# A change to a kernel

A Trainium2 kernel in raw Bass. Each change is traced through the code before it is run; then its result is given, and at the end why.

## The inputs

From the reference program:

~~~python
D_MODEL = 1024
BATCH = 1
SEQ = 1024
DEPTH = 2
HEAD_DIM = 64
Q_HEADS = 8
KV_HEADS = 2
GROUP = Q_HEADS // KV_HEADS
ATTN_WIDTH = Q_HEADS * HEAD_DIM
KV_WIDTH = KV_HEADS * HEAD_DIM
WINDOW = 128
BLOCK = 128
POOL_WIDTH = D_MODEL - ATTN_WIDTH
POOL_WINDOWS = (2, 4, 8, 16)
POOL_GROUPS = len(POOL_WINDOWS)
POOL_GC = POOL_WIDTH // POOL_GROUPS
EVEN_IN = ATTN_WIDTH + 2 * KV_WIDTH + ATTN_WIDTH + POOL_WIDTH + POOL_WIDTH
EVEN_MIX = ATTN_WIDTH + POOL_WIDTH
CONV_WIDTH = D_MODEL
CONV_K = 31
ODD_IN = 3 * CONV_WIDTH
EPS = 1e-6
NEG = -1e30
N_EVEN = (DEPTH + 1) // 2
N_ODD = DEPTH // 2
DEPTH_2 = 1
N_META = 16
D_MIX = D_MODEL
D_ATTN = D_MIX // 2
N_ATTN_HEADS = D_ATTN // HEAD_DIM
D_CONV = D_MIX - D_ATTN
N_CONV_GROUPS = D_CONV // HEAD_DIM
CONV_WIDTH_2 = 3
D_FF = 4 * D_MODEL
Q_BLOCK = 128
EPS_2 = 1e-5
NEG_INF = -1e30
D_IN_PROJ = 3 * D_ATTN + N_ATTN_HEADS + 3 * D_CONV
_drawn_inputs = setup_inputs
def setup_inputs(seed=0):
    out = dict(first_inputs(seed))
    for name, value in second_inputs(seed + 1).items():
        if name != "x":
            out[name + "_2"] = value
    return out
def setup_inputs(seed=0):
    import zlib
    import numpy as np
    out = dict(_drawn_inputs(seed))
    spreads = {}
    factors = {'a_sinks': 3.003,
     'c_ln_b': 3.596,
     'norm_mix_g_2': 3.249,
     'out_norm_g_2': 40.784,
     'norm_mlp_g_2': 12.432,
     'final_norm_g_2': 19.163}
    for name, (base, spread) in spreads.items():
        noise = np.random.default_rng([zlib.crc32(name.encode()), seed]).standard_normal(out[name].shape)
        drawn = base * np.exp(spread * noise) if base else spread * noise
        out[name] = __import__('jax').numpy.asarray(drawn.astype(out[name].dtype))
    for name, factor in factors.items():
        out[name] = (out[name] * factor).astype(out[name].dtype)
    return out
~~~

## The kernel

This version passes the check below. Parts that the changes do not touch are left out, as marked.

~~~python
from contextlib import ExitStack
import concourse.bass as bass
from concourse import mybir
ALU = mybir.AluOpType
ACT = mybir.ActivationFunctionType
AX = mybir.AxisListType
F32 = mybir.dt.float32
F32R = mybir.dt.float32r
BF16 = mybir.dt.bfloat16
I32 = mybir.dt.int32
P = 128
S = 1024
D = 1024
KD = D // P
NB = S // P
HALF = 512
HD = 64
HEADS = 8
GROUP = 4
META = 16
# ... lines 21 to 23 left out
DF = 4 * D
# ... lines 25 to 36 left out
FG = 4
NG = DF // (FG * P)
# ... lines 39 to 74 left out
REST = [*range(C_IN2 + 8, C_IN2 + 17), *range(C_IN2 + 21, C_IN2 + 25)]
# ... lines 76 to 82 left out
NP = NG * FG // 2
WORDER += [FF1[0], FF1[2]]
P_END = len(WORDER)
EARLY = ((0, 1), (1, 1), (0, 2), (1, 2))
PRODUCTS = list(EARLY) + [(n, q) for n in range(2) for q in (5, 6, 7, 4, 3)]
PRODUCTS += [(n, q) for n in range(2, NP) for q in (1, 5, 6, 7, 2, 4, 3)]
MADE = {product: i + 1 for i, product in enumerate(PRODUCTS)}
U2, U3, C22, R22, C11, R11, C21, R21, C12, R12 = range(10)
TAKEN = [(0, t) for t in (U2, U3, C22, R22, C11, R11, C21, R21)] + [(1, C11), (1, R11), (0, C12), (0, R12)]
TAKEN += [(1, t) for t in (U2, U3, C22, R22, C21, R21, C12, R12)]
TAKEN += [(n, t) for n in range(2, NP) for t in (U2, U3, C22, R22, R11, C21, R21, C12, R12)]
TOOK = {taken: i + 1 for i, taken in enumerate(TAKEN)}
SQUARED = [(0, R22), (0, R11), (0, R21), (1, R11), (0, R12)] + [(1, t) for t in (R22, R21, R12)]
SQUARED += [(n, t) for n in range(2, NP) for t in (R22, R11, R21, R12)]
QUARTER = {R11: 0, R12: 1, R21: 2, R22: 3}
SUMS = [(1, 0), (1, 1), (1, 2), (1, 3), (3, 0), (3, 1), (3, 2), (3, 3)] + [(4, k) for k in range(4)]
HIGHS = [(0, 0)] + [o for k in range(1, 5) for o in ((0, k), (1, k - 1))] + [(0, k) for k in range(5, KD)]
HIGHS += [(i, part) for i in (3, 2, 4) for part in range(2)]
# ... lines 101 to 107 stand in the diff
JOBS += [(n, g, 1) for g in GLU_ORDER[:5] for n in (N_B, N_A)]
JOBS += [(N_G, g, 0) for g in range(KD)]
JOBS += [((N_A, N_B)[n], g, 1) for g, n in LAST_GLU]
JOBS += [(OUT1, k, 0) for k in range(KD)]
# ... lines 112 to 116 left out
JOB = {job: n for n, job in enumerate(JOBS)}
# ... lines 118 to 124 left out
USE = {C_IN0 + n: USE0 + i for i, n in enumerate(ORDER0)}
USE.update({c: USE0 + 18 + n for n, c in enumerate(REST)})
USE.update({C_OUT2 + n: USE0 + 18 + len(REST) + n for n in range(KD)})
USE_MLP = USE0 + 18 + len(REST) + KD
# ... lines 129 to 131 left out
NW = 3
N_PRE0, N_MLP = range(2)
# ... lines 134 to 140 left out
class Signal:
# ... lines 142 to 144 left out
    def by(self, ins):
        self.n += 1
        ins.then_inc(self.sem, 1)
# ... lines 148 to 153 left out
def build(nc, x, meta, weights, gains, taps, pool_w, pool_scale, conv_w, b_f, sinks, final_g, out):
    with ExitStack() as ctx:
        top = [-(-nc.sbuf_base // 64) * 64]
# ... lines 157 to 163 left out
        def at(name, shape, offset, dt=F32):
            return nc.alloc_sbuf_tensor_at(name, shape, dt, offset=offset)
        o_x = top[0]
        X = fixed("X", [P, KD, S])
        o_xh = top[0]
        o_xl = o_xh + KD * L * 4
        XHM = fixed("XHM", [P, KD, L], F32R)
        XLM = fixed("XLM", [P, KD, L], F32R)
        XH, XL = XHM[:, :, META:], XLM[:, :, META:]
        o_wl = top[0]
        WRAW = fixed("WRAW", [P, NW, D])
        WL = at("WL", [P, NW, D], o_wl, F32R)
        WH = fixed("WH", [P, NW, D], F32R)
        o_rb = top[0] + 4 * META
        RBM = fixed("RBM", [P, L])
        RB = RBM[:, META:]
        IDENT = fixed("IDENT", [P, P])
        GROUPS = fixed("GROUPS", [P, P])
# ... lines 182 to 187 stand in the diff
        CONVW = fixed("CONVW", [P, 4, 3])
        BF = fixed("BF", [8, 1])
        SINKS = fixed("SINKS", [P, HEADS])
        EPS = fixed("EPS", [P, 2])
        o_dist = top[0]
        DIST = fixed("DIST", [P, 2 * P])
        INVC = fixed("INVC", [P, 16])
        o_rt = top[0]
# ... lines 196 to 198 left out
        area = top[0]
        assert area + 75904 <= nc.sbuf_usable_end, (area, nc.sbuf_usable_end)
        XTOK = at("XTOK", [P, NB, D], area)
# ... lines 202 to 217 left out
        TAPW = at("TAPW", [P, KD, TAPS], area + 74688)
# ... lines 219 to 253 left out
        XSH = at("XSH", [P, 4, HALF], o_xh, F32R)
        XSL = at("XSL", [P, 4, HALF], o_xh + 8192, F32R)
        XKH = at("XKH", [P, 4, S], o_xh + 16384, F32R)
        XKL = at("XKL", [P, 4, S], o_xh + 32768, F32R)
        o_t = {1: (area + 49920, area + 58112), 2: (area, area + 8192), 3: (area + 66304, area + 16384),
               4: (o_xh + 49152, o_xh + 57344)}
# ... lines 260 to 262 left out
        STAGE = at("STAGE", [P, 4, HALF], area + 24576)
        o_set = (area + 32768, o_x + 8192)
        WS = [at(f"WS{e}", [P, 4, HALF], o_set[e]) for e in range(2)]
        WSL = [at(f"WSL{e}", [P, 4, HALF], o_set[e], F32R) for e in range(2)]
        WSH = [at(f"WSH{e}", [P, 4, HALF], o_set[e] + 8192, F32R) for e in range(2)]
# ... lines 268 to 284 stand in the diff
        def mix_bank(g):
            return bank((2, 0, 2, 4)[g], 2)
        def out_slot(b):
            return PS[:, (b % 4) * S:(b % 4 + 1) * S]
        def slot0(c):
            return PS[:, (c % 3) * S:(c % 3 + 1) * S]
        def bank(b, n=1):
            return PS[:, b * HALF:(b + n) * HALF]
        def sem(name):
            return ctx.enter_context(nc.semaphore(name))
        x_in = [sem(f"x_in{b}") for b in range(NB)]
# ... lines 296 to 300 left out
        w_ready = sem("w_ready")
        consts = sem("consts")
        psum_full = sem("psum_full")
        evacuated = sem("evacuated")
        x_hi = sem("x_hi")
        x_split = sem("x_split")
        squared = sem("squared")
# ... lines 308 to 397 left out
        t_sum = sem("t_sum")
        sa_in = [sem("s3_in0"), sem("s3_in1")]
        s4_in = [sem("s4_in0"), sem("s4_in1")]
        ff_sum = sem("ff_sum")
        ws_hi = sem("ws_hi")
        ws_ready = sem("ws_ready")
        ff_made = sem("ff_made")
        ff_took = sem("ff_took")
        ff_copied = sem("ff_copied")
        a_hi = sem("a_hi")
        a_split = sem("a_split")
        o_ready = sem("o_ready")
        stored = [sem(f"stored{n}") for n in range(4)]
        block = ctx.enter_context(nc.Block())
        I_C, I_B, I_F, I_V, I_K, I_Q = 0, 8, 12, 13, 17, 21
# ... lines 413 to 417 left out
        def unit2(n):
            h, r = divmod(n, PER_HEAD)
            half, i = (0, r) if r < len(UNITS2[0]) else (1, r - len(UNITS2[0]))
            at_col, tiles = 0, []
# ... lines 422 to 447 left out
        V = (C1[0], C2, C1[1])
# ... lines 449 to 454 left out
        def v_count(i):
            u = V[i % 3]
            ff1 = NP // 2 if u == C2 else NP // 2 - 1
            return 16 * (len(range(u, P_END, NW)) + ff1 + i // 3 + 1)
        def w_low(*which):
            return P_END + W_LOWS.index(which) + 1
        def x_high(*which):
            return X_MLP + HIGHS.index(which) + 1
        def x_low(*which):
            return X_MLP + LOWS.index(which) + 1
# ... lines 465 to 472 stand in the diff
            return WH[:, C2, HALF:] if n % 2 == 0 else WH3[:, HALF:]
        def c2_low(n):
            return WL[:, C2, HALF:] if n % 2 == 0 else WL3[:, HALF:]
        def rows(t, halves=slice(0, 4)):
            return t[:, halves, :].rearrange("p a b -> p (a b)")
        def tokens(h):
            return slice(h * HALF, (h + 1) * HALF)
        def conv_out(h):
            return slice(0, HALF) if h == 0 else slice(TAPS - 1 + HALF, TAPS - 1 + S)
# ... lines 482 to 490 left out
        def freed_by(ins, job):
            ins.then_inc(bank_free[JOB[job] % 4], 1)
# ... lines 493 to 508 left out
        def _(sp):
# ... lines 510 to 600 left out
            sp.dma_start(X[:, 0:4, :], XD[:, 0:4, :]).then_inc(x_back, 16)
            sp.dma_start(X[:, 4:8, :], XD[:, 4:8, :]).then_inc(x_back, 16)
            for p in range(P_OUT2 + 3, P_END):
                load(p)
            def made(n, q):
                if n >= 0:
                    sp.wait_ge(ff_made, MADE[n, q])
            def load_c1(n):
                made(n - 2, 2)
                sp.dma_start(WRAW[:, C1[n % 2], :], weights[FF1[2 * n]]).then_inc(w_in[C1[n % 2]], 16)
# ... lines 611 to 613 left out
            def load_s3(n):
                made(n - 2, 7)
                sp.dma_start(WS[n % 2][:, 2, :], weights[FF1[2 * n]][:, 0:HALF]).then_inc(sa_in[n % 2], 16)
# ... lines 617 to 619 left out
            sp.wait_ge(psum_full, USE_MLP)
# ... lines 621 to 626 left out
            sp.wait_ge(t_sum, len(SUMS))
            load_c2(1)
            load_s3(1)
            load_s4(1)
            for n in range(2, NP):
                load_s3(n)
                if n >= 4:
# ... lines 634 to 682 stand in the diff
            def const(ins):
                pool.wait_ge(made.sem, made.by(ins))
            g = nc.gpsimd
            const(g.memset(IDENT[:], 0.0))
            const(g.affine_select(out=IDENT[:], in_=IDENT[:], compare_op=ALU.not_equal, fill=1.0, base=0,
# ... lines 688 to 711 left out
            def high(p):
# ... lines 713 to 715 left out
                g.dma_start(WH[:, u, :], weights[WORDER[p]]).then_inc(w_hi[u], 16)
            def low(p):
# ... lines 718 to 766 left out
            def made(n, q):
                if n >= 0:
                    pool.wait_ge(ff_made, MADE[n, q])
# ... lines 770 to 799 left out
            def low_sums(n):
                for i in range(2):
                    pool.wait_ge(ws_hi, 4 * n + 2 * i + 2)
                    two = slice(2 * i, 2 * i + 2)
# ... lines 804 to 838 left out
            pool.wait_ge(psum_full, USE_MLP)
            high_c2(0)
            pool.wait_ge(t_sum, SUMS.index((3, 2)) + 1)
            g.tensor_tensor(rows(TS[2], slice(0, 3)), rows(TS[3], slice(0, 3)), X[:, 0:3, 0:HALF], ALU.add)\
                .then_inc(ff_sum, 1)
            pool.wait_ge(t_sum, SUMS.index((3, 3)) + 1)
            g.tensor_tensor(TS[2][:, 3, :], TS[3][:, 3, :], X[:, 3, 0:HALF], ALU.add).then_inc(ff_sum, 1)
# ... lines 846 to 853 left out
            pool.wait_ge(t_sum, len(SUMS))
# ... lines 855 to 858 left out
            for n in range(2, NP):
# ... lines 860 to 863 left out
                    low_c1(n)
                sums(n)
                low_c2(n)
# ... lines 867 to 893 stand in the diff
            def transposes_in():
                pe.wait_ge(consts, 2)
                for b in range(NB):
                    if b >= 2:
                        pe.wait_ge(evacuated, b - 1)
                    pe.wait_ge(x_in[b], 16)
                    for k in range(KD):
                        last = nc.tensor.transpose(slot(b)[:, k * P:(k + 1) * P], XTOK[:, b, k * P:(k + 1) * P], IDENT[:])
                    full.by(last)
            def three(dst, wh, wl, xh, xl, first, last, cols=None):
                for n, (w, v) in enumerate(((wh, xh), (wh, xl), (wl, xh))):
                    for a, b in cols or ((0, HALF), (HALF, S)):
                        m = nc.tensor.matmul(dst[:, a:b], w, v[:, a:b], start=first and n == 0,
                                             stop=last and n == 2)
                return m
            def chunk(p, x_ready, meta=False, hooks=None):
                c = WORDER[p]
                u, use = p % NW, USE[c]
                pe.wait_ge(w_ready, p + 1)
                first = p < P_OUT0[0]
                pe.wait_ge(evacuated, max(use - 2, USE0) if first else use - 1)
# ... lines 915 to 926 left out
                m.then_inc(psum_full, 1)
# ... lines 928 to 1266 left out
            def head_norm(m_):
                h, half = divmod(m_, 2)
# ... lines 1269 to 1300 left out
            def out2(n, ks):
                p = P_OUT2 + n
                u, use = p % NW, USE[C_OUT2 + n]
# ... lines 1304 to 1318 left out
            def took(n, t):
                if n >= 0:
                    pe.wait_ge(ff_took, TOOK[n, t])
            def product(n, q):
# ... lines 1323 to 1350 left out
                elif q == 7:
                    pe.wait_ge(ws_ready, 2 * n + 2)
                    if n == 0:
                        pe.wait_ge(n_rb, N_MLP + 1)
# ... lines 1355 to 1359 left out
                elif q == 4:
                    pe.wait_ge(w_ready, w_low(2, n))
# ... lines 1362 to 1369 left out
                for k in range(4):
                    if n == 0:
# ... lines 1372 to 1375 left out
                        elif q == 5:
                            pe.wait_ge(x_split, x_low(1, k))
                        elif q in (4, 6, 7):
                            pe.wait_ge(x_split, x_low({6: 2, 7: 3, 4: 4}[q], k // 2))
                    c = slice(k * P, (k + 1) * P)
                    for i, (a, b) in enumerate(((w[0], x[0]), (w[0], x[1]), (w[1], x[0]))):
                        m = nc.tensor.matmul(dst, a[:, c], b[:, k, :], start=new and k == 0 and i == 0,
                                             stop=k == 3 and i == 2, skip_group_check=True)
                m.then_inc(ff_made, 1)
            def mlp():
                for i, (n, q) in enumerate(PRODUCTS):
                    product(n, q)
                    if i == len(EARLY) - 2:
# ... lines 1389 to 1419 stand in the diff
                chunk(c, X_IN0, hooks={3: (lambda: norm_sum(N_PRE0),), 6: (lambda: norm_wide(N_PRE0),)} if c == 2 else None)
            block0()
            out0()
# ... lines 1423 to 1453 left out
            for n in range(2):
                out2(n, ORDER2[:-1])
            for n in range(2):
# ... lines 1457 to 1463 stand in the diff
                           (SINKS, sinks), (PW, pool_w)):
                act.dma_start(t[:], src).then_inc(small_in, 16)
            act.wait_ge(consts, 9)
            act.wait_ge(small_in, 16 * 6)
            nc.scalar.activation(SMALL[:, 94:95], GAINS[:, G_PRE0, 0:1], ACT.Copy, scale=GAINS[:, G_PRE0, 0:1])
            def hi(k, src, gain):
                nc.scalar.activation(XH[:, k, :], src, ACT.Copy, scale=GAINS[:, gain, k:k + 1]).then_inc(x_hi, 1)
            def half_hi(h, k, src):
                nc.scalar.activation(XH[:, k, tokens(h)], src, ACT.Copy).then_inc(x_hi, 1)
            def half_square(h, e, k, src):
# ... lines 1474 to 1478 left out
                nc.scalar.activation(dst, src, ACT.Square).then_inc(h_squared[h], 1)
# ... lines 1480 to 1483 left out
            def square(n, k, src, sq=SQ):
# ... lines 1485 to 1488 left out
                nc.scalar.activation(sq[:, k % 2, :], src, ACT.Square).then_inc(squared, 1)
# ... lines 1490 to 1493 left out
            act.wait_ge(evacuated, NB)
# ... lines 1495 to 1513 left out
            for t in range(UNITS0):
# ... lines 1515 to 1517 left out
                if t < 2:
                    for j in range(GROUP):
                        ins = nc.scalar.copy(PT0[:, 2 * j + 1, :], bank(4, 2)[:, (2 * j + 1) * P:(2 * j + 2) * P])
                else:
                    ins = nc.scalar.copy(PT0[:].rearrange("p a b -> p (a b)"), bank(4, 2))
# ... lines 1523 to 1552 left out
            made = [0]
# ... lines 1554 to 1578 left out
            for k in range(KD):
# ... lines 1580 to 1588 left out
                if k == 6:
                    act.wait_ge(turned, 2)
                    for n in range(KD):
                        ins = nc.scalar.activation(XHM[:, n, 0:META], bank(7)[:, n * META:(n + 1) * META], ACT.Copy,
# ... lines 1593 to 1740 left out
            for c in range(4):
# ... lines 1742 to 1747 left out
                if c == 1:
                    act.wait_ge(evacuated, USE[C_IN2 + I_F] + 1)
                    z, e = T2[0][0:8, :], T2[1][0:8, :]
                    for f, s, b in ((ACT.Abs, 1.0, 0.0), (ACT.Exp, -1.0, 0.0), (ACT.Ln, 1.0, 1.0)):
                        ins = nc.scalar.activation(e, z if f == ACT.Abs else e, f, scale=s, bias=b)
# ... lines 1753 to 1777 left out
            def weights_of(n):
                h, half, tiles, width, first, last = unit2(n)
# ... lines 1780 to 1840 left out
            for k in range(KD):
                act.wait_ge(evacuated, USE[C_OUT2 + k] + 1)
                act.dma_start(HKEPT[:, k, :], X[:, k, :]).then_inc(x_kept, 16)
                dst, src = (XSH[:, k, :], X[:, k, 0:HALF]) if k < 4 else (XKH[:, k - 4, :], X[:, k, :])
                nc.scalar.activation(dst, src, ACT.Copy, scale=GAINS[:, G_MLP, k:k + 1]).then_inc(x_hi, 1)
                if k >= 2:
                    act.wait_ge(sq_added, (KD - 1) * N_MLP + k - 1)
                nc.scalar.activation(bank(4, 2) if k else RB[:], X[:, k, :], ACT.Square).then_inc(squared, 1)
                if 1 <= k <= 4:
                    gained_hi(k - 1)
                if k < 4:
                    act.wait_ge(x_split, x_low(0, k))
                    act.wait_ge(x_kept, 16 * (4 + KD + k + 1))
                    act.wait_ge(squared, KD * N_MLP + k + 1)
                    nc.scalar.activation(X[:, k, :], X[:, k, :], ACT.Copy,
                                         scale=GAINS[:, G_MLP, k:k + 1]).then_inc(x_gained, 1)
            act.wait_ge(psum_full, USE_MLP)
            def sums_hi(i):
                for part in range(2):
                    if i == 2:
                        act.wait_ge(ff_sum, 2)
                    else:
                        act.wait_ge(t_sum, SUMS.index((i, 2 * part + 1)) + 1)
                    two = slice(2 * part, 2 * part + 2)
                    nc.scalar.activation(rows(TH[i], two), rows(TS[i], two), ACT.Copy).then_inc(x_hi, 1)
            def weights_hi(n):
                for i in range(4):
                    act.wait_ge(ff_sum, 2 + 4 * n + i + 1)
                    nc.scalar.activation(WSH[n % 2][:, i, :], WS[n % 2][:, i, :], ACT.Copy).then_inc(ws_hi, 1)
            def copied(n, q):
                act.wait_ge(ff_made, MADE[n, q])
                if q == 2:
                    dst = STAGE[:, n, :]
                else:
                    if n == 0:
                        act.wait_ge(n_wide, N_MLP + 1)
                    else:
                        act.wait_ge(ff_took, TOOK[n - 1, C12])
                    dst = SUM2[:]
                nc.scalar.copy(dst, product_bank(n, q)).then_inc(ff_copied, 1)
# ... lines 1881 to 1894 stand in the diff
            weights_hi(0)
            copied(0, 2)
            copied(1, 2)
            sums_hi(4)
            copied(0, 1)
            for n, t in SQUARED:
                if (n, t) == (0, R12):
                    weights_hi(1)
                if t == R22 and n >= 1:
# ... lines 1904 to 1915 stand in the diff
                    act.wait_ge(o_ready, b - 1)
                r = SMALL[:, 76 + b % 2:77 + b % 2]
                ins = nc.scalar.activation(OSQ[:], out_slot(b), ACT.Square, accum_out=r)
                act.wait_ge(astep.sem, astep.by(ins))
                nc.scalar.activation(SMALL[:, 78 + b % 2:79 + b % 2], r, ACT.Sqrt, scale=1.0 / D,
# ... lines 1921 to 1923 left out
        def _(dve):
            def then(ins):
                dve.wait_ge(step.sem, step.by(ins))
            def lo(x_ready, k, src, gain):
                dve.wait_ge(x_hi, x_ready + k + 1)
                v.scalar_tensor_tensor(out=XL[:, k, :], in0=src, scalar=GAINS[:, gain, k:k + 1], in1=XH[:, k, :].bitcast(F32),
                                       op0=ALU.mult, op1=ALU.subtract).then_inc(x_split, 1)
            def half_lo(h, x_ready, k, src):
                dve.wait_ge(x_hi, x_ready[h] + k + 1)
                v.tensor_tensor(XL[:, k, tokens(h)], src, XH[:, k, tokens(h)].bitcast(F32),
                                ALU.subtract).then_inc(x_split, 1)
            def half_add(h, e, k):
# ... lines 1936 to 1939 left out
                v.tensor_tensor(so_far if k < KD - 1 else SSUMH[h], so_far, SQH[:, h, k % 2, :],
                                ALU.add).then_inc(h_added[h], 1)
# ... lines 1942 to 1944 left out
            def add_square(n, k, sq=SQ, ssum=SSUM):
                if k == 0:
                    return
                dve.wait_ge(squared, KD * n + k + 1)
# ... lines 1949 to 1958 left out
            def take(c, dst):
                use = USE[c]
# ... lines 1961 to 2002 left out
            def take_gate(g):
                use = USE0 + 14 + g
# ... lines 2005 to 2012 left out
            def maxima0(t):
                n, half = divmod(t, 2)
# ... lines 2015 to 2021 left out
                for j in range(GROUP):
                    ins = v.tensor_tensor_reduce(SS0[:, t % 2, j, k0:], slot(0)[:, j * 2 * P + k0:(j + 1) * 2 * P],
# ... lines 2024 to 2031 left out
            def output0(t):
                n, half = divmod(t, 2)
# ... lines 2034 to 2435 left out
            def operand_lo(k):
                dve.wait_ge(x_hi, x_high(0, k))
                dst, src, high = ((XSL[:, k, :], X[:, k, 0:HALF], XSH[:, k, :]) if k < 4 else
# ... lines 2439 to 2453 left out
            def sums_lo(i):
                for part in range(2):
                    two = slice(2 * part, 2 * part + 2)
# ... lines 2457 to 2463 left out
            for k in range(KD):
                use = USE[C_OUT2 + k]
# ... lines 2466 to 2491 left out
            def take_product(n, t):
                def took(t):
                    dve.wait_ge(ff_took, TOOK[n, t])
                def made(q):
                    dve.wait_ge(ff_made, MADE[n, q])
                def from_bank(q):
                    return product_bank(n, q)
                if t == U2:
                    made(6)
                    dve.wait_ge(ff_copied, COPIES.index((n, 1)) + 1)
                    ins = v.tensor_tensor(SUM2[:], SUM2[:], from_bank(6), ALU.add)
                elif t == U3:
# ... lines 2504 to 2507 left out
                    ins = v.tensor_tensor(SUM3[:], SUM2[:], from_bank(7), ALU.add)
                elif t == C22:
                    made(5)
                    took(U3)
                    ins = v.tensor_tensor(from_bank(6), SUM3[:], from_bank(5), ALU.add)
                elif t == C11:
                    dve.wait_ge(ff_copied, COPIES.index((n, 2)) + 1)
                    ins = v.tensor_tensor(from_bank(2), STAGE[:, n, :], bank(BANKS[n][1]), ALU.add)
                elif t == C21:
                    made(4)
                    ins = v.tensor_tensor(from_bank(4), SUM2[:], from_bank(4), ALU.add)
                elif t == C12:
                    made(3)
                    ins = v.tensor_tensor(from_bank(3), SUM2[:], from_bank(3), ALU.add)
                else:
                    q = QUARTER[t]
                    if t == R11:
                        made(2)
                        if n < 2:
                            took(C11)
# ... lines 2528 to 2555 stand in the diff
                r = SMALL[:, 80:81]
                if b >= 1:
# ... lines 2558 to 2564 stand in the diff
    n = w.shape[1] // P
    return w.reshape(KD, P, n, P).transpose(2, 1, 0, 3).reshape(n, P, D)
def _columns(np, v):
    return v.reshape(-1, P).T
def kernel(**inputs):
# ... lines 2570 to 2574 left out
    q = w[:, 0:512].reshape(D, 2, GROUP, HD).transpose(0, 2, 1, 3).reshape(D, 512)
# ... lines 2576 to 2611 left out
        args.append(nc.dram_tensor(name, t.shape, mybir.dt.from_np(t.dtype), kind="ExternalInput").ap())
# ... lines 2613 to 2616 left out
~~~

## The check

Each version is built for the chip and then run in the instruction-level simulator with its race detector on. The run must end, and the outputs must be finite and agree with the reference within bounds. A version can fail by a data race, a semaphore race, a deadlock, NaN or inf, wrong values, a read of memory that it has not written, or a refusal by the build. The simulator fills memory that was never written with NaN and refuses most reads of bytes that still belong to an earlier tile. The race detector takes semaphore waits and drains, with what follows from them, as order. Queue order serves between TensorE's matmuls and transposes, except in the row-tile case below; on another engine it does not order a compute instruction's write after an earlier compute instruction's read, whatever the distance. It also counts as data races, when nothing orders them, two engines on one PSUM bank and 32-partition quadrant, reads included; two matmuls from different row tiles of one tiling mode into one bank and quadrant; and two Pool instructions in which different Q7 cores both read or both write the same 16 partitions, the cores being counted from each operand's start partition. A wait on an engine's compute instruction covers its earlier compute instructions. Most reads of SBUF or PSUM bytes last written under another tensor's name are refused, padding included.

## Change 1, to the kernel above

~~~diff
--- before.py
+++ after.py
@@ -101,7 +101,13 @@
 LOWS = [(0, 0), (0, 1)] + [o for k in range(2, 6) for o in ((0, k), (1, k - 2))] + [(0, 6), (0, 7)]
 LOWS += [(i, part) for i in (3, 2, 4) for part in range(2)]
 W_LOWS = [(2, 0), (1, 2), (1, 3), (2, 1)] + [o for n in range(2, NP) for o in ((1, n), (2, n)) if o not in ((1, 2), (1, 3))]
-W_LOWS += [(0, i) for i in range(NG * FG)]
+W_LOWS += [(0, i) for i in range(4 * NG * FG)]
+ORDER = (1, 5, 6, 7, 2, 4, 3)
+PAIRED = ((1, 5), (6, 7), (2, 4), (3,))
+NC = NG * FG
+TILES = [(0, r) for r in range(7)]
+TILES += [(c // FG + (c % FG > 0), r) for c in range(1, NC) for r in ((6,), (0, 1), (2, 3), (4, 5))[c % FG]
+          if c // FG + (c % FG > 0) < NG]
 COPIES = [(0, 2), (1, 2)] + [(n, 1) for n in range(NP)]
 JOBS = [(OUT0, k, 0) for k in range(KD)] + [(OUT0, k, 1) for k in range(KD)]
 JOBS += [(n, g, 0) for g in GLU_ORDER for n in (N_B, N_A)]
@@ -182,6 +188,7 @@
         IDENTB = fixed("IDENTB", [P, P], BF16)
         MASKB = fixed("MASKB", [P, P], BF16)
         COLSEL = fixed("COLSEL", [P, 15])
+        o_rowsel = top[0]
         ROWSEL = fixed("ROWSEL", [8, 8, P])
         GAINS = fixed("GAINS", [P, NGAIN, KD])
         PSCALE = fixed("PSCALE", [P, 4])
@@ -268,17 +275,29 @@
         WRAW3 = at("WRAW3", [P, D], o_x)
         WL3 = at("WL3", [P, D], o_x, F32R)
         WH3 = at("WH3", [P, D], o_x + 4096, F32R)
+        R11B = at("R11B", [P, HALF], o_rowsel)
+        TOUT = {2: at("TOUT2", [P, HALF], o_x + 24576), 3: at("TOUT3", [P, HALF], o_x + 28672),
+                4: at("TOUT4", [P, HALF], o_x + 30720)}
         SUM2 = at("SUM2", [P, HALF], o_dist)
         SUM3 = at("SUM3", [P, HALF], o_x + 26624)
-        AD = nc.dram_tensor("hidden", (NG * FG, P, S), F32, kind="Internal").ap()
+        AD = nc.dram_tensor("inner", (NG, 7, P, 2, HALF), F32, kind="Internal").ap()
         HKEPT = nc.dram_tensor("h_kept", (P, KD, S), F32, kind="Internal").ap()
-        o_a = (area + 32768, area + 40960, o_xh, o_xh + 8192, area + 49920, area + 58112, area, area + 8192)
-        ARAW = [at(f"ARAW{n}", [P, S], o) for n, o in enumerate(o_a)]
-        AL = [at(f"AL{n}", [P, S], o, F32R) for n, o in enumerate(o_a)]
-        AH = [at(f"AH{n}", [P, S], o + 4096, F32R) for n, o in enumerate(o_a)]
-        GFIN = at("GFIN", [P, D], o_xh + 16384)
-        OT = at("OT", [P, 4, D], o_xh + 20480)
-        OSQ = at("OSQ", [P, D], o_xh + 36864)
+        o_op = (o_xh, o_xh + 8192, area + 49920, area + 58112, area, area + 8192, area + 16384, o_xh + 16384,
+                o_xh + 24576, o_xh + 32768, o_xh + 40960, area + 66304)
+        OPR = [at(f"OPR{n}", [P, 2, HALF], o) for n, o in enumerate(o_op)]
+        OPL = [at(f"OPL{n}", [P, 2, HALF], o, F32R) for n, o in enumerate(o_op)]
+        OPH = [at(f"OPH{n}", [P, 2, HALF], o + 4096, F32R) for n, o in enumerate(o_op)]
+        o_v = (area + 32768, area + 40960)
+        VS = [at(f"VS{e}", [P, 4, 2, P], o) for e, o in enumerate(o_v)]
+        VSL = [at(f"VSL{e}", [P, 4, 2, P], o, F32R) for e, o in enumerate(o_v)]
+        VSH = [at(f"VSH{e}", [P, 4, 2, P], o + 4096, F32R) for e, o in enumerate(o_v)]
+        o_acc = ([o_xh + 49152 + 4096 * n for n in range(4)], [o_x + 4096 * n for n in range(4)],
+                 [o_x + 14336 + 4096 * n for n in range(4)], [o_x + 28672, area + 24576, area + 28672, o_xh + 63488])
+        ACC = [[at(f"ACC{j}_{n}", [P, (S, S, S, HALF)[n]], o) for n, o in enumerate(o_acc[j])] for j in range(FG)]
+        HT = [at(f"HT{n}", [P, HALF], o_rb + 2048 * n) for n in range(2)]
+        GFIN = at("GFIN", [P, D], o_xh + 24576)
+        OT = at("OT", [P, 4, D], o_xh + 28672)
+        OSQ = at("OSQ", [P, D], o_xh + 45056)
         PS = ctx.enter_context(nc.psum_tensor("PS", [P, 8 * HALF], F32))
         def slot(n):
             return PS[:, (n % 2) * S:(n % 2 + 1) * S]
@@ -465,8 +484,33 @@
         BANKS = ({1: 2, 2: 2, 5: 4, 3: 4, 6: 5, 7: 6, 4: 6}, {1: 3, 2: 3, 5: 1, 3: 1, 6: 7, 7: 0, 4: 0})
         def product_bank(n, q):
             return bank((0, 1)[n] if n < 2 and q == 2 else BANKS[n % 2][q])
-        def out_bank(i):
-            return bank((4, 6, 0, 2)[i % 4], 2)
+        BANK2 = {1: 4, 5: 5, 6: 2, 7: 3, 2: 0, 4: 1, 3: 7}
+        LOW_BANK = 6
+        def made2(c, q):
+            return len(PRODUCTS) + 7 * c + ORDER.index(q) + 1
+        def accumulated(c, q):
+            return USE_MLP + 4 * c + next(i for i, qs in enumerate(PAIRED) if q in qs) + 1
+        def acc(j, q):
+            n = next(i for i, qs in enumerate(PAIRED) if q in qs)
+            half = PAIRED[n].index(q)
+            return ACC[j][n][:, half * HALF:(half + 1) * HALF]
+        def op_slot(g, r):
+            return (7 * g + r) % 12
+        def op_in(r):
+            return x_in[2 + r] if r < 6 else sa_in[0]
+        def op_count(g, r):
+            return (16 if r < 6 else 8 * NP) + 16 * (g + 1)
+        def v_blocks(t, i):
+            return t[:, V[i % 3], :].rearrange("p (e a b m) -> p e a b m", e=2, a=2, b=2)
+        def rows_of(n, q):
+            return R11B[:] if q == 0 and n % 2 else STAGE[:, q, :]
+        def tiles_at(c):
+            gr = c // FG + (c % FG > 0)
+            return [(gr, r) for r in ((6,), (0, 1), (2, 3), (4, 5))[c % FG] if gr < NG]
+        T_OUT = len(SUMS)
+        H_OUT = len(SUMS) + 4 * NP
+        S_OUT = 2 + 4 * NP
+        TAKES = len(TAKEN)
         def c2_raw(n):
             return WRAW[:, C2, :] if n % 2 == 0 else WRAW3[:]
         def c2_high(n):
@@ -634,49 +678,71 @@
                     load_c1(n)
                 load_c2(n)
                 load_s4(n)
-            def load_a(f):
-                sp.dma_start(ARAW[f % 8][:], AD[f]).then_inc(sa_in[f // FG % 2], 16)
+            def made_v(c, q):
+                sp.wait_ge(ff_made, made2(c, q))
+            def load_op(gr, r):
+                sp.dma_start(OPR[op_slot(gr, r)][:], AD[gr, r]).then_inc(op_in(r), 16)
+            def kept(gr):
+                for q in (0, 2, 3):
+                    sp.wait_ge(stored[q], 16 * (2 * gr + 2))
+                sp.wait_ge(stored[1], 64 * (2 * gr + 2))
             def load_v(i):
                 if i >= 3:
-                    sp.wait_ge(psum_full, USE_MLP + 2 * (i - 2))
+                    made_v(i - 3, 4)
                 sp.dma_start(WRAW[:, V[i % 3], :], weights[FF2[i]]).then_inc(w_in[V[i % 3]], 16)
+            def load_h(m):
+                j, n = m // 5, m % 5
+                e, half = {0: (0, 0), 1: (1, 0), 2: (1, 1), 4: (0, 1)}[n]
+                free = m - 2 if n == 4 else m - 1
+                sp.wait_ge(ff_took, TOOK[NP - 1, R12])
+                if free > 0:
+                    sp.wait_ge(t_sum, H_OUT + free)
+                t = 0 if n in (0, 2) else 1
+                sp.dma_start(HT[t][:], HKEPT[:, 2 * j + e, tokens(half)]).then_inc(x_in[t], 16)
             made(NP - 2, 2)
             load_v(0)
             made(NP - 2, 4)
             load_v(1)
-            made(NP - 2, 3)
-            for n in range(4):
-                sp.wait_ge(stored[n], 16 * 4)
-            load_a(0)
-            load_a(1)
+            kept(1)
             made(NP - 1, 1)
-            load_a(2)
-            load_a(3)
+            load_op(0, 0)
+            load_op(0, 1)
             made(NP - 1, 5)
-            load_a(4)
-            load_a(5)
+            load_op(0, 2)
+            load_op(0, 3)
             made(NP - 1, 6)
-            load_a(6)
-            load_a(7)
+            load_op(0, 4)
+            load_op(0, 5)
+            made(NP - 1, 7)
+            load_op(0, 6)
+            load_op(1, 4)
             made(NP - 1, 2)
             load_v(2)
             made(NP - 1, 3)
-            sp.wait_ge(ff_took, TOOK[NP - 1, C12])
-            for k in range(KD):
-                sp.dma_start(X[:, k, :], HKEPT[:, k, :]).then_inc(x_in[k], 16)
+            for r in range(4):
+                load_op(1, r)
+            for i in range(3, NC):
+                load_v(i)
+                gr = (i - 2) // FG + 1
+                if i % FG == 1 and i > FG and i // FG < NG:
+                    made_v(i - 2, 1)
+                    load_op(i // FG, 5)
+                    made_v(i - 2, 5)
+                    load_op(i // FG, 6)
+                if i % FG == 2 and gr >= 2 and gr < NG:
+                    kept(gr)
+                    for r in range(5):
+                        made_v(FG * (gr - 2) + 3, ORDER[r + 2])
+                        load_op(gr, r)
+                m = i - FG - 1
+                if 0 <= m < 20 and m % 5 != 3:
+                    load_h(m)
             sp.dma_start(GFIN[:], final_g).then_inc(small_in, 16)
-            for i in range(3, NG * FG):
-                load_v(i)
-                if i % FG == 2 and 2 <= i // FG + 1 < NG:
-                    for n in range(4):
-                        sp.wait_ge(stored[n], 16 * (2 * (i // FG) + 4))
-                    for f in range((i // FG + 1) * FG, (i // FG + 2) * FG):
-                        load_a(f)
             for b in range(NB):
                 sp.wait_ge(o_ready, b + 1)
                 sp.dma_start(out[b * P:(b + 1) * P, :], OT[:, b % 4, :]).then_inc(stored[b % 4], 16)
             for n in range(4):
-                sp.wait_ge(stored[n], 16 * (NP + NB // 4))
+                sp.wait_ge(stored[n], (64 if n == 1 else 16) * NP + 16 * (NB // 4))
         @block.gpsimd
         def _(pool):
             made = Signal(consts)
@@ -867,27 +933,50 @@
                 low_sums(n)
             def high_v(i):
                 if i >= 3:
-                    pool.wait_ge(psum_full, USE_MLP + 2 * (i - 2))
+                    pool.wait_ge(ff_made, made2(i - 3, 4))
                 g.dma_start(WH[:, V[i % 3], :], weights[FF2[i]]).then_inc(w_hi[V[i % 3]], 16)
-            def low_v(i):
-                u = V[i % 3]
+            def sums_v(i):
+                u, e = V[i % 3], i % 2
+                raw, low, high = (v_blocks(t, i) for t in (WRAW, WL, WH))
+                t = VS[e]
+                def free(q):
+                    if i >= 2:
+                        pool.wait_ge(ff_made, made2(i - 2, q))
                 pool.wait_ge(w_in[u], v_count(i))
+                free(5)
+                g.tensor_tensor(t[:, 0], raw[:, 1, :, 0, :], raw[:, 1, :, 1, :], ALU.add).then_inc(ff_sum, 1)
+                free(6)
+                pool.wait_ge(ff_sum, S_OUT + 4 * i + 1)
+                g.tensor_tensor(t[:, 1], t[:, 0], raw[:, 0, :, 0, :], ALU.subtract).then_inc(ff_sum, 1)
+                free(7)
+                g.tensor_tensor(t[:, 2], raw[:, 0, :, 0, :], raw[:, 1, :, 0, :], ALU.subtract).then_inc(ff_sum, 1)
+                free(3)
+                pool.wait_ge(ff_sum, S_OUT + 4 * i + 2)
+                g.tensor_tensor(t[:, 3], raw[:, 0, :, 1, :], t[:, 1], ALU.subtract).then_inc(ff_sum, 1)
+                pool.wait_ge(ff_sum, S_OUT + 4 * i + 4)
                 pool.wait_ge(w_hi[u], v_count(i))
-                g.tensor_tensor(WL[:, u, :], WRAW[:, u, :], WH[:, u, :].bitcast(F32), ALU.subtract)\
-                    .then_inc(w_ready, 1)
+                g.tensor_tensor(WL[:, u, 0:HALF], WRAW[:, u, 0:HALF], WH[:, u, 0:HALF].bitcast(F32),
+                                ALU.subtract).then_inc(w_ready, 1)
+                for h in range(2):
+                    two = slice(2 * h, 2 * h + 2)
+                    pool.wait_ge(ws_hi, 4 * NP + 2 * i + h + 1)
+                    g.tensor_tensor(VSL[e][:, two], VS[e][:, two], VSH[e][:, two].bitcast(F32),
+                                    ALU.subtract).then_inc(w_ready, 1)
+                g.tensor_tensor(low[:, 1, :, 1, :], raw[:, 1, :, 1, :], high[:, 1, :, 1, :].bitcast(F32),
+                                ALU.subtract).then_inc(w_ready, 1)
             made(NP - 2, 2)
             high_v(0)
             made(NP - 2, 4)
             high_v(1)
             made(NP - 2, 3)
-            low_v(0)
-            low_v(1)
+            sums_v(0)
+            sums_v(1)
             made(NP - 1, 2)
             high_v(2)
-            low_v(2)
-            for i in range(3, NG * FG):
-                high_v(i)
-                low_v(i)
+            for i in range(2, NC):
+                if i + 1 < NC:
+                    high_v(i + 1)
+                sums_v(i)
         @block.tensor
         def _(pe):
             full = Signal(psum_full)
@@ -1389,31 +1478,46 @@
                         norm_sum(N_MLP, RB)
                     if (n, q) == (0, 5):
                         norm_wide(N_MLP)
-                for i in range(NG * FG):
-                    g = i // FG
-                    pe.wait_ge(w_ready, w_low(0, i))
-                    for e in range(2):
-                        j = 2 * i + e
-                        if j >= 4:
-                            pe.wait_ge(evacuated, USE_MLP + j - 3)
-                        else:
-                            took(NP - 1, (U2, U2, C12, R11)[j])
-                            took(NP - 1, (U2, R22, R21, R12)[j])
-                            took(NP - 2, R12)
-                        for k in range(FG):
-                            pe.wait_ge(a_split, FG * g + k + 1)
-                            w0, a = (e * FG + k) * P, (FG * g + k) % 8
-                            m = three(out_bank(j), WH[:, V[i % 3], w0:w0 + P], WL[:, V[i % 3], w0:w0 + P], AH[a][:], AL[a][:],
-                                      k == 0, k == FG - 1)
-                        m.then_inc(psum_full, 1)
-                return USE_MLP + 2 * NG * FG
-            def turn_out(use):
-                pe.wait_ge(evacuated, use)
+                for c in range(NC):
+                    for q in ORDER:
+                        product_v(c, q)
+            def product_v(c, q):
+                gr, e, u = c // FG, c % 2, V[c % 3]
+                r = ORDER.index(q)
+                pe.wait_ge(w_ready, w_low(0, 4 * c + {1: 0, 5: 1, 6: 1, 7: 2, 2: 2, 4: 3, 3: 3}[q]))
+                if c % FG == 0:
+                    pe.wait_ge(a_split, 2 * TILES.index((gr, r)) + 2)
+                if c >= 1:
+                    pe.wait_ge(evacuated, accumulated(c - 1, q))
+                elif q in (1, 5, 6):
+                    took(NP - 2, R12)
+                else:
+                    took(NP - 1, R11 if q == 7 else R12)
+                x = op_slot(gr, r)
+                for a in range(2):
+                    if q in (1, 2, 4):
+                        block_ = {1: (0, 0), 2: (0, 1), 4: (1, 1)}[q]
+                        w0 = (block_[0] * FG + 2 * a + block_[1]) * P
+                        wh, wl = WH[:, u, w0:w0 + P], WL[:, u, w0:w0 + P]
+                    else:
+                        n = {5: 0, 6: 1, 7: 2, 3: 3}[q]
+                        wh, wl = VSH[e][:, n, a, :], VSL[e][:, n, a, :]
+                    m = three(bank(BANK2[q]), wh, wl, OPH[x][:, a, :], OPL[x][:, a, :], a == 0, a == 1, ((0, HALF),))
+                m.then_inc(ff_made, 1)
+            def turn_out():
                 for b in range(NB):
+                    if b == 0:
+                        pe.wait_ge(ff_took, TAKES + 7 * (FG - 1) + 4)
+                    if b == 3:
+                        pe.wait_ge(evacuated, accumulated(NC - 1, 3))
+                    if b == 4:
+                        pe.wait_ge(ff_took, TAKES + 7 * FG)
                     if b >= 4:
                         pe.wait_ge(o_ready, b - 3)
                     for k in range(KD):
-                        m = nc.tensor.transpose(out_slot(b)[:, k * P:(k + 1) * P], X[:, k, b * P:(b + 1) * P], IDENT[:])
+                        q = ((2, 3), (4, 5))[k % 2][b // 4]
+                        m = nc.tensor.transpose(out_slot(b)[:, k * P:(k + 1) * P],
+                                                acc(k // 2, q)[:, b % 4 * P:(b % 4 + 1) * P], IDENT[:])
                     m.then_inc(turned, 1)
             transposes_in()
             for c in range(14):
@@ -1457,7 +1561,8 @@
                 out2(n, ORDER2[-1:])
             for n in range(2, KD):
                 out2(n, ORDER2)
-            turn_out(mlp())
+            mlp()
+            turn_out()
         @block.scalar
         def _(act):
             for t, src in ((GAINS, gains), (PSCALE, pool_scale), (CONVW, conv_w), (BF, b_f),
@@ -1881,14 +1986,29 @@
             def square_kept(n, t):
                 q = QUARTER[t]
                 act.wait_ge(ff_took, TOOK[n, t])
-                nc.scalar.activation(STAGE[:, q, :], STAGE[:, q, :], ACT.Square).then_inc(squared, 1)
-                act.wait_ge(squared, KD * (N_MLP + 1) + SQUARED.index((n, t)) + 1)
-                act.dma_start(AD[2 * n + q // 2][:, tokens(q % 2)], STAGE[:, q, :]).then_inc(stored[q], 16)
-            def hidden_hi(f):
-                act.wait_ge(sa_in[f // FG % 2], 16 * (NP // 2 + FG * (f // (2 * FG) + 1)))
-                if f >= 2 * FG:
-                    act.wait_ge(psum_full, USE_MLP + 2 * FG * (f // FG - 1))
-                nc.scalar.activation(AH[f % 8][:], ARAW[f % 8][:], ACT.Copy).then_inc(a_hi, 1)
+                nc.scalar.activation(rows_of(n, q), rows_of(n, q), ACT.Square).then_inc(squared, 1)
+                if t != R12:
+                    act.wait_ge(squared, KD * (N_MLP + 1) + SQUARED.index((n, t)) + 1)
+                    act.dma_start(AD[n // 2, {R11: 0, R21: 4, R22: 6}[t]][:, n % 2, :], rows_of(n, q)).then_inc(stored[q], 16)
+            def sums_kept(n):
+                for i, (r, t) in enumerate(((3, TOUT[3][:]), (1, STAGE[:, 1, :]), (2, TOUT[2][:]), (5, TOUT[4][:]))):
+                    act.wait_ge(t_sum, T_OUT + 4 * n + i + 1)
+                    act.dma_start(AD[n // 2, r][:, n % 2, :], t).then_inc(stored[1], 16)
+            def tile_hi(gr, r):
+                i, x = TILES.index((gr, r)), op_slot(gr, r)
+                act.wait_ge(op_in(r), op_count(gr, r))
+                nc.scalar.activation(OPH[x][:], OPR[x][:], ACT.Copy).then_inc(x_hi, 1)
+                for a in range(2):
+                    if i == 0 and a == 0:
+                        act.wait_ge(ff_took, TOOK[NP - 2, R12])
+                    else:
+                        act.wait_ge(a_split, 2 * i + a)
+                    nc.scalar.copy(bank(LOW_BANK), OPR[x][:, a, :]).then_inc(a_hi, 1)
+            def sums_v_hi(i):
+                for h in range(2):
+                    two = slice(2 * h, 2 * h + 2)
+                    act.wait_ge(ff_sum, S_OUT + 4 * i + 2 * h + 2)
+                    nc.scalar.activation(VSH[i % 2][:, two], VS[i % 2][:, two], ACT.Copy).then_inc(ws_hi, 1)
             sums_hi(3)
             sums_hi(2)
             norm(N_MLP)
@@ -1904,12 +2024,26 @@
                     copied(n, 1)
                     if n < NP - 1:
                         weights_hi(n + 1)
+                if t == R22 and n >= 1:
+                    sums_kept(n - 1)
                 if (n, t) == (NP - 1, R22):
-                    hidden_hi(0)
-                    hidden_hi(1)
+                    sums_v_hi(0)
+                    tile_hi(0, 0)
+                if (n, t) == (NP - 1, R11):
+                    tile_hi(0, 1)
+                    sums_v_hi(1)
+                if (n, t) == (NP - 1, R21):
+                    tile_hi(0, 2)
+                    tile_hi(0, 3)
                 square_kept(n, t)
-            for f in range(2, NG * FG):
-                hidden_hi(f)
+            for r in range(4, 7):
+                tile_hi(0, r)
+            sums_kept(NP - 1)
+            for c in range(1, NC):
+                if c + 1 < NC:
+                    sums_v_hi(c + 1)
+                for gr, r in tiles_at(c):
+                    tile_hi(gr, r)
             for b in range(NB):
                 act.wait_ge(turned, 2 + b + 1)
                 if b >= 2:
@@ -2528,28 +2662,94 @@
                     else:
                         took({R22: C22, R21: C21, R12: C12}[t])
                     if n >= 1:
-                        dve.wait_ge(stored[q], 16 * n)
-                    ins = v.scalar_tensor_tensor(out=STAGE[:, q, :], in0=from_bank({R11: 2, R22: 6, R21: 4, R12: 3}[t]),
+                        dve.wait_ge(stored[q], (64 if q == 1 else 16) * n)
+                        dve.wait_ge(t_sum, T_OUT + 4 * (n - 1 if t == R11 else n))
+                    ins = v.scalar_tensor_tensor(out=rows_of(n, q), in0=from_bank({R11: 2, R22: 6, R21: 4, R12: 3}[t]),
                                                  scalar=0.0, in1=RB[:, tokens(q % 2)], op0=ALU.max, op1=ALU.mult)
                 ins.then_inc(ff_took, 1)
-            def hidden_lo(f):
-                dve.wait_ge(a_hi, f + 1)
-                v.tensor_tensor(AL[f % 8][:], ARAW[f % 8][:], AH[f % 8][:].bitcast(F32), ALU.subtract).then_inc(a_split, 1)
+            def sums_out(n):
+                r11, r12, r21, r22 = (rows_of(n, q) for q in range(4))
+                dve.wait_ge(squared, KD * (N_MLP + 1) + SQUARED.index((n, R12)) + 1)
+                if n >= 1:
+                    dve.wait_ge(stored[1], 64 * n)
+                v.tensor_tensor(TOUT[3][:], r22, r12, ALU.subtract).then_inc(t_sum, 1)
+                dve.wait_ge(t_sum, T_OUT + 4 * n + 1)
+                v.tensor_tensor(r12, r12, r11, ALU.subtract).then_inc(t_sum, 1)
+                v.tensor_tensor(TOUT[2][:], TOUT[3][:], r11, ALU.add).then_inc(t_sum, 1)
+                dve.wait_ge(t_sum, T_OUT + 4 * n + 3)
+                v.tensor_tensor(TOUT[4][:], r21, TOUT[2][:], ALU.subtract).then_inc(t_sum, 1)
+            def tile_lo(gr, r):
+                i, x = TILES.index((gr, r)), op_slot(gr, r)
+                for a in range(2):
+                    dve.wait_ge(a_hi, 2 * i + a + 1)
+                    v.tensor_tensor(OPL[x][:, a, :], bank(LOW_BANK), OPH[x][:, a, :].bitcast(F32),
+                                    ALU.subtract).then_inc(a_split, 1)
+            def accumulate(c, n):
+                j = c % FG
+                qs = PAIRED[n]
+                dve.wait_ge(ff_made, made2(c, qs[-1]))
+                src = bank(BANK2[qs[0]], len(qs))
+                if c < FG:
+                    if (c, n) == (2, 0):
+                        dve.wait_ge(stored[1], 64 * NP)
+                    if (c, n) == (3, 0):
+                        for q in (0, 2, 3):
+                            dve.wait_ge(stored[q], 16 * NP)
+                    v.tensor_copy(ACC[j][n][:], src).then_inc(evacuated, 1)
+                else:
+                    dve.wait_ge(evacuated, accumulated(c - FG, qs[0]))
+                    if c > FG:
+                        dve.wait_ge(t_sum, H_OUT + min(c - FG, 20))
+                    v.tensor_tensor(ACC[j][n][:], ACC[j][n][:], src, ALU.add).then_inc(evacuated, 1)
+            def residual(m):
+                j, n = m // 5, m % 5
+                t = (0, 1, 0, 0, 1)[n]
+                q = (2, 4, 5, 3, 3)[n]
+                dve.wait_ge(x_in[t], 16 + 16 * (2 * j + (1 if n < 2 else 2)))
+                dve.wait_ge(evacuated, accumulated(m + FG, 3))
+                if n == 4:
+                    dve.wait_ge(t_sum, H_OUT + m)
+                v.tensor_tensor(acc(j, q), acc(j, q), HT[t][:], ALU.subtract if n == 3 else ALU.add).then_inc(t_sum, 1)
+            def combined(j, *steps):
+                for n in steps:
+                    dst, a, b, after = ((6, 6, 1, 0), (7, 7, 6, 1), (2, 2, 1, 0), (4, 4, 7, 2), (1, 5, 6, 3), (5, 5, 7, 5),
+                                        (3, 3, 1, 5))[n]
+                    dve.wait_ge(evacuated, accumulated(NC - FG + j, {0: 6, 1: 6, 6: 3}.get(n, 2)))
+                    if after:
+                        dve.wait_ge(ff_took, TAKES + 7 * j + after)
+                    v.tensor_tensor(acc(j, dst), acc(j, a), acc(j, b), ALU.add).then_inc(ff_took, 1)
             for n, t in TAKEN:
-                if (n, t) == (NP - 1, R22):
-                    hidden_lo(0)
-                    hidden_lo(1)
+                if n == NP - 1 and t in (R22, R11, C21, C12):
+                    tile_lo(0, (R22, R11, C21, C12).index(t))
                 take_product(n, t)
-            for f in range(2, 2 * FG):
-                hidden_lo(f)
-            for j in range(2 * NG * FG):
-                k, g = j % KD, j // KD
-                dve.wait_ge(psum_full, USE_MLP + j + 1)
-                if g == 0:
-                    dve.wait_ge(x_in[k], 32)
-                v.tensor_tensor(X[:, k, :], X[:, k, :], out_bank(j), ALU.add).then_inc(evacuated, 1)
-                if g >= 1 and k in (3, 4, 5, 6) and FG * (g + 1) < NG * FG:
-                    hidden_lo(FG * (g + 1) + k - 3)
+                if t == R12 and n < NP - 1:
+                    sums_out(n)
+            tile_lo(0, 4)
+            tile_lo(0, 5)
+            for c in range(NC):
+                tiles = tiles_at(c) if c else [(0, 6)]
+                last = c >= NC - FG
+                j = c % FG
+                accumulate(c, 0)
+                if tiles:
+                    tile_lo(*tiles[0])
+                accumulate(c, 1)
+                if last:
+                    combined(j, 0, 1)
+                if c == 0:
+                    sums_out(NP - 1)
+                if tiles[1:] and j < 3:
+                    tile_lo(*tiles[1])
+                accumulate(c, 2)
+                if tiles[1:] and j == 3:
+                    tile_lo(*tiles[1])
+                if last:
+                    combined(j, 2, 3, 4, 5)
+                accumulate(c, 3)
+                if last:
+                    combined(j, 6)
+                if 0 <= c - FG < 20:
+                    residual(c - FG)
             dve.wait_ge(small_in, 16 * 7)
             for b in range(NB):
                 dve.wait_ge(mo_root, 1 + b + 1)
@@ -2558,7 +2758,7 @@
                     dve.wait_ge(o_ready, b)
                 then(v.reciprocal(r, SMALL[:, 78 + b % 2:79 + b % 2]))
                 if b >= 4:
-                    dve.wait_ge(stored[b % 4], 16 * (NP + b // 4))
+                    dve.wait_ge(stored[b % 4], (64 if b % 4 == 1 else 16) * NP + 16 * (b // 4))
                 v.scalar_tensor_tensor(out=OT[:, b % 4, :], in0=out_slot(b), scalar=r, in1=GFIN[:],
                                        op0=ALU.mult, op1=ALU.mult).then_inc(o_ready, 1)
 def _stream(np, w):
~~~

### Trace

1. The hunks, in order.
- Constants: `W_LOWS` grows to 4 entries per output chunk; `TILES` and `PAIRED` are added. NP=16, NG=8, NC=32.
- Buffers: `R11B` lies on ROWSEL, `TOUT` and `ACC` on X, XLM and STAGE, `OPR/OPL/OPH` in 12 slots, `VS*` on the WS area, `HT` on RB. `AD` becomes (8,7,P,2,512).
- Helpers: `BANK2`, `op_slot`, `op_in` (x_in[2..7], sa_in[0]), `op_count`.
- SP: `load_op`, `kept`, `load_h`. Pool: `sums_v`.
- PE: `product_v`, `turn_out`. ACT: `sums_kept`, `tile_hi`, `sums_v_hi`. DVE: `sums_out`, `tile_lo`, `accumulate`, `residual`, `combined`.

2. Algebra. `sums_v` makes S1=A21+A22, S2=S1-A11, S3=A11-A21, S4=A12-S2. `sums_out` makes T3=R22-R12, T1=R12-R11, T2=T3+R11 and R21-T2, the negated T4. `combined` gives U2=P6+P1, U3=U2+P7, C11=P2+P1, C21=P4+U3, acc1=P5+U2, C22=P5+U3, C12=P3+acc1. That is the Winograd form, with the sign of P4 absorbed. `residual` adds h(1,1) to acc5, which also feeds C12; step n=3 subtracts it from acc3 again and n=4 adds h(0,1). The values are right.

3. Overlaps of `ACC`. ACC[2][2] is o_x+22528..26624 and meets TOUT2 at 24576; `(c, n) == (2, 0)` waits for `stored[1]` at 64*16, after every TOUT store. ACC[3][0] meets TOUT3 and TOUT4, covered by the same wait. ACC[3][1..2] meet STAGE; `(3, 0)` waits for stored 0, 2 and 3 at 256. ACC[0] spans o_xh+49152..63488, ACC[3][3] ends at 65536, and XHM+XLM end at 66560. GFIN (24576..28672) is loaded after `made_v(28,4)`; slot 8 last holds (6,2), read by products up to c=27. Closed.

4. PSUM. Product 15 uses banks 3, 1, 7, 0. V products 1, 5, 6 (banks 4, 5, 2) wait for R12 of n=14; product 7 (bank 3) waits for R11 of 15; banks 0, 1, 7 wait for R12 of 15. Bank 6 alternates ACT copy and DVE read: `act.wait_ge(a_split, 2 * i + a)` against `dve.wait_ge(a_hi, 2 * i + a + 1)`. For c≥1 each product waits `accumulated(c - 1, q)`. In `turn_out` b=0 waits for ff_took TAKES+25, after DVE's reads of banks 0..5; b=3 waits for the last read of bank 7; b=4 waits TAKES+28. No bank is shared at once.

5. Weights. `sums_v(i)` gives 4 w_ready: WL half 0, VSL 0:2, VSL 2:4, A22 low. Product 4 waits for offset 3 and 5/6 for offset 1, which match. VS reuse: `free(5)`, `free(6)`, `free(7)`, `free(3)` name products of i-2. In-place WL follows the sums through `S_OUT + 4 * i + 4`. First trip i=0 follows made(14,3); last i=31 follows made2(29,·). Closed.

6. Is there a wait cycle? ACT runs tile_hi(0,0) before squaring R22 of 15; DVE runs tile_lo(0,0) before taking R22, and so on in step: (0,1) at R11, (0,2) and (0,3) at R21 against C21 and C12. tile_hi(0,6) needs tile_lo(0,5), which comes before `accumulate(0, 0)`. sums_kept(15) follows tile_hi(0,6), and DVE's sums_out(15) follows tile_lo(0,6). SP's load_h(m) at i=m+5 needs residual(m-1), which needs c=m+3=i-2, loaded already. No cycle.

7. R rows. R11 alternates STAGE[0] and R11B, so at n it waits for `T_OUT + 4 * (n - 1)`, which is sums_out(n-2). The other quarters wait for sums_out(n-1) and their stores. At n=1, (1,R11) comes before (0,R12) and asks only T_OUT and stored[0]≥16. Closed.

8. HT. x_in[0] and x_in[1] wait 16+16*(2j+1 or 2j+2). Each load_h waits for the residual that read the previous contents, so one load is in flight per semaphore. Closed.

9. x_in[2+r] for operand tiles. `op_count(g, r)` is 16+16(g+1). Can two loads be in flight on one semaphore? SP issues `load_op(0, 4)` after made(15,6), then `load_op(0, 5)`, `made(NP - 1, 7)`, `load_op(0, 6)`, `load_op(1, 4)`. Both (0,4) and (1,4) add 16 to x_in[6], to 32 and then 48. tile_hi(0,4) waits for 32. Their slots are 4 and 11, so no slot reuse orders them, and SP waits for no x_in between these two loads. The made(15,7) wait concerns PE's old product, which reads no tile (0,4). Nothing puts completion of (0,4), or its wait on ACT, before (1,4) is issued.

10. Does queue order close it? Both come from SP. The Trainium skill's DMA page says HWDGE completion is not FIFO per issuing engine, and that when two in-flight DMAs share a semaphore the later one's engine completions can fill the earlier one's count. So 32 can be met by increments of (1,4) while (0,4) is still landing.

11. Further places. (0,0) and (1,0) share x_in[2]; SP issues (1,0) after made(15,3). Product (15,3) uses bank 1, freed by C22, which DVE takes before tile_lo(0,0); the printed lines give no order with tile_hi(0,0). (1,4) against (2,4): the latter waits made_v(3,3); product (3,3) needs accumulated(2,3) and sums_v_hi(3), both ahead of tile_hi(1,4) in ACT's c=3 trip. Tile (2,2) does close: product (3,2) needs accumulated(2,2), which DVE runs after tile_lo(1,2) and tile_lo(1,3). sa_in[0] closes as well: (1,6) waits made_v(3,5), past product (0,3), which needs tile (0,6).

12. Weighing. Values, space, banks and wait cycles close. What remains is x_in[6], where loads (0,4) and (1,4) are issued almost back to back and the wait for 32 lies between their increments, with the same weakness on x_in[2..5]. The printed kernel elsewhere gives in-flight loads separate semaphores, as with `sa_in` and the two HT semaphores, or waits only on totals. The forecast is a semaphore race at tile_hi's wait; the doubt is whether the detector takes one queue's completions as ordered.

Verdict before the run: it fails with a semaphore race (chance of passing: 37 in 100).

### Result

The version failed with a semaphore race.

~~~text
SemaphoreRace: SP (I-851) increments semaphore 102:x_in2 from 32 to 48 and is not ordered after Activation (I-15928)'s wait for it >= 32, which can be met by SP (I-837) (incremented it to 32) and also by this update: on hardware the wait may pass after either.
~~~

## Trying a fix

Step 11 found it, on step 9's ground: semaphore 102, `x_in2`, gets `load_op(0, 0)` (I-837, to 32) and `load_op(1, 0)` (I-851, to 48), while `tile_hi(0, 0)` (I-15928) waits for 32. Every reload must follow the previous load's completion, so `load_op` itself should wait.

~~~diff
--- before.py
+++ after.py
@@ -682,4 +682,6 @@
                 sp.wait_ge(ff_made, made2(c, q))
             def load_op(gr, r):
+                if gr:
+                    sp.wait_ge(op_in(r), op_count(gr - 1, r))
                 sp.dma_start(OPR[op_slot(gr, r)][:], AD[gr, r]).then_inc(op_in(r), 16)
             def kept(gr):
~~~

Each later increment of an operand semaphore now follows the full count of the load before it, which suffices for a wait for at least that count. The helper serves `x_in[2]` to `x_in[7]` and `sa_in[0]`, so (0, 4) against (1, 4) closes too. SP waits only for loads it has already issued, so no wait cycle arises, and counts and space stay. What remains is a second fault behind the first, perhaps at `TOUT` or `R11B`, whose earlier users are partly unprinted. Chance of passing: 76 in 100.

The patched version passed the check.

The run confirms that the added wait ends the race (not run on a chip). It cures the fault in one helper, covering `load_op(1, 4)` and also (2,4) after (1,4), which step 11 leaves open. For pairs such as (1,2) and (2,2) it adds nothing. SP now holds `load_v(2)` until (0,4) has landed. "Every reload must follow the previous load's completion" is too strong: following ACT's wait would also serve.

## Why change 1 failed

An increment that a wait for at least a count did not count is safe when it is ordered after that wait, or after the increments that the wait counted; `load_op(1, 0)` had neither. Before the change, neighbouring groups alternated between the two `sa_in` semaphores, and group 2 was loaded only after `psum_full` showed that group 0 had been used.

A chip would be exposed too: by the Trainium skill's DMA page, ACT could read a tile that has not fully landed.

The trace in hindsight. The verdict before the run was right. Step 9 decided it, with step 10's rule: two loads on one semaphore, and nothing that orders the second. It led with x_in[6], while the message names the pair (0,0) and (1,0) that step 11 had left open. No run shows whether x_in[6] would also be reported; the patched version orders it by the same line of `load_op`.

Step 6 is false where it says that load_h(m) "needs residual(m-1), which needs c=m+3=i-2". The wait is for `H_OUT + free` with free = m-1, so the last residual it needs is m-2, at c = m+2 = i-3, and m-3 when n is 4. Its finding of no cycle stands.

To carry over. When a change prefetches a second set of tiles on the semaphores of the first, check for each semaphore that, before the second load is issued, the issuing queue waits either for the first load's full count or for something that is itself ordered after the consumer's wait.
